# A change to a kernel

A Trainium2 kernel in raw Bass. Each change is traced through the code before it is run; then its result is given, and at the end why.

## The inputs

From the reference program:

~~~python
D_MODEL = 1024
BATCH = 1
SEQ = 512
DEPTH = 1
DEC_BATCH = 8
DEC_SEQ = 4
PAST_LEN = 2048
PAGE_SIZE = 128
HEAD_DIM = 64
ATTN_WIDTH = D_MODEL // 2
ATTN_HEADS = ATTN_WIDTH // HEAD_DIM
SSM_WIDTH = D_MODEL - ATTN_WIDTH
SSM_GROUP_CH = 16
SSM_GROUPS = SSM_WIDTH // SSM_GROUP_CH
SSM_STATE = 64
WINDOWS = (128, 512, 2048)
DILATIONS = (1, 4, 16)
MAX_WINDOW = 2048
N_BUCKETS = 32
MAX_EXACT = 16
BUCKET_MAX_DIST = 2048
N_EXPERT_GROUPS = 4
EXPERTS_PER_GROUP = 4
EXPERT_TOP_K = 2
D_EXPERT = 512
NORM_EPS = 1e-6
DT_MIN = 1e-3
DT_MAX = 1e-1
F32 = jnp.float32
kernel_name = "hymba_dilated_s5_hmoe_step"
~~~

The reference program's inputs, by name, type and shape:

~~~text
x_prompt: float32 [1, 512, 1024]
x_sample: float32 [8, 4, 1024]
c_prompt: float32 [1, 1024]
c_sample: float32 [8, 1024]
cache_k: float32 [1, 8, 2048, 8, 64]
cache_v: float32 [1, 8, 2048, 8, 64]
state_ssm_re: float32 [1, 8, 32, 64]
state_ssm_im: float32 [1, 8, 32, 64]
rel_bias: float32 [32, 8]
ada_w: float32 [1, 1024, 6144]
ada_b: float32 [1, 6144]
norm1_g: float32 [1, 1024]
w_in: float32 [1, 1024, 2048]
ssm_a_re: float32 [1, 32, 64]
ssm_a_im: float32 [1, 32, 64]
ssm_log_dt: float32 [1, 32]
ssm_b_re: float32 [1, 32, 64, 16]
ssm_b_im: float32 [1, 32, 64, 16]
ssm_c_re: float32 [1, 32, 16, 64]
ssm_c_im: float32 [1, 32, 16, 64]
ssm_d: float32 [1, 32, 16]
glu_a: float32 [1, 32, 16, 16]
glu_b: float32 [1, 32, 16, 16]
attn_out_g: float32 [1, 512]
ssm_out_g: float32 [1, 512]
w_out: float32 [1, 1024, 1024]
norm2_g: float32 [1, 1024]
router_g_w: float32 [1, 1024, 4]
router_g_b: float32 [1, 4]
router_e_w: float32 [1, 4, 1024, 4]
router_e_b: float32 [1, 4, 4]
w_gate: float32 [1, 4, 4, 1024, 512]
w_up: float32 [1, 4, 4, 1024, 512]
w_down: float32 [1, 4, 4, 512, 1024]
final_norm_g: float32 [1024]
~~~

## The kernel

This version passes the check below. Parts that the changes do not touch are left out, as marked.

~~~python
from contextlib import ExitStack
import numpy as np
import concourse.bass as bass
from concourse import mybir
F32 = mybir.dt.float32
U32 = mybir.dt.uint32
I32 = mybir.dt.int32
ALU = mybir.AluOpType
ACT = mybir.ActivationFunctionType
AX = mybir.AxisListType
P = 128
D = 1024
KD = D // P
SEQ = 512
NSEQ, TDEC = 8, 4
NS = NSEQ * TDEC
NTOK = SEQ + NS
TW = [P] * (SEQ // P) + [NS]
NT = len(TW)
QT = SEQ // P
# ... lines 21 to 25 left out
BUCKETS, MAX_EXACT = 32, 16
GRP, GC, ST = 32, 16, 64
STT = GRP * ST // P
CH = 128
NG, EPG = 4, 4
NE = NG * EPG
FE = 512
EPS = 1e-6
EXTRA = 8
NTILE = NE + EXTRA
NEG = -1.0e30
CROWS = [r for r in range(PAST) if r >= PAST - WINDOWS[1] or r % DILATIONS[2] < TDEC]
CK = len(CROWS)
CB = CK // P
DK = CK + NS
SLOT = 4096
# ... lines 42 to 92 left out
    cols, at = {}, 0
# ... lines 94 to 97 left out
    return np.concatenate(list(blocks.values()), axis=1), cols
# ... lines 99 to 112 left out
class Order:
    def __init__(self, eng, sem, base=0):
        self.eng, self.sem, self.n = eng, sem, base
    def __call__(self, ins):
        ins.then_inc(self.sem, 1)
        self.n += 1
        self.eng.wait_ge(self.sem, self.n)
# ... lines 120 to 123 left out
def _build(nc, I, O, ctx):
    B0 = 16512
    def at(name, shape, off, dt=F32):
        assert off % 32 == 0 and B0 + off + 4 * int(np.prod(shape[1:])) <= 229368, name
        return nc.alloc_sbuf_tensor_at(name, shape, dt, offset=B0 + off)
    def sem(name):
        return ctx.enter_context(nc.semaphore(name))
    RING, E, C, SM = 0, 65536, 98304, 98304 + 6656
    HT, QK, V, U = 106496, 123904, 141312, 151552
    TAB, W = 160256, 176640
# ... lines 134 to 138 left out
    ering = [at(f"ering{i}", [P, SLOT], RING + 16384 * i) for i in range(R2)]
# ... lines 140 to 142 left out
    def cst(name, rows=P):
        a, b = CCOL[name]
        return const[0:rows, a:b]
    sm_at = [SM]
    def small(name, cols, rows=P, dt=F32):
# ... lines 148 to 157 left out
    stat = small("stat", 64)
# ... lines 159 to 198 left out
    x2 = at("x2", [P, NT, D], QK)
    mod3P = at("mod3P", [P, 3, D], QK + 20480)
    mod3S = at("mod3S", [NS, 3, D], TAB)
# ... lines 202 to 205 left out
    rb = at("rb", [1, 20], W + 29312)
    rt_at = [TAB + 12288]
    def rt(name, shape, dt=F32):
        n = int(np.prod(shape[1:])) * 4
        if rt_at[0] <= W < rt_at[0] + n:
            rt_at[0] = W + 29440
        t = at(name, shape, rt_at[0], dt)
        rt_at[0] += (n + 31) // 32 * 32
        return t
    lg = rt("logits", [P, NT, 20])
    g4a, g4b, g4c = [rt(n, [P, NT, 4]) for n in ("g4a", "g4b", "g4c")]
    ghot = rt("ghot", [P, NT, 4])
    gmax, gsum = rt("gmax", [P, NT]), rt("gsum", [P, NT])
    e16 = rt("e16", [P, NT, NE])
    esel, o1, o2 = [rt(n, [P, NT, 4]) for n in ("esel", "o1", "o2")]
    v1, v2, w1, w2 = [rt(n, [P, NT]) for n in ("v1", "v2", "w1", "w2")]
    E1, E2, M = [rt(n, [P, NT, NE]) for n in ("E1", "E2", "M")]
    pos = rt("pos", [P, NT, NE])
    cnt, nx, xb, nx2 = [rt(n, [P, NE]) for n in ("cnt", "nx", "xb", "nx2")]
    slot = rt("slotrow", [P, NT, NE])
    sl = [rt("slot0", [P, NT]), rt("slot1", [P, NT])]
    ms = [rt("inslot0", [P, NT]), rt("inslot1", [P, NT])]
    td = rt("tile_dist", [P, NT, NTILE])
    tt = [rt("tile_tok0", [P, NT, NTILE]), rt("tile_tok1", [P, NT, NTILE])]
    tm = rt("tile_tmp", [P, NT, NTILE])
    slot1h = at("slot1h", [P, 2, NT, P], HT + 8192)
    gidx = rt("gidx", [P, NTILE], U32)
    sidx = rt("sidx", [P, 2, NT], U32)
# ... lines 234 to 239 stand in the diff
    a_s = at("a_s", [P, 2, FE], W + 16384)
    a_t = at("a_t", [P, 2, FE], W + 20480)
# ... lines 242 to 248 stand in the diff
    g_d = nc.dram_tensor("g_d", [HEADS, 640], F32).ap()
    h2_d = nc.dram_tensor("h2_d", [NTOK, D], F32).ap()
    y_d = nc.dram_tensor("y_d", [NTILE * P, D], F32).ap()
    made = {}
    def s(name):
        if name not in made:
            made[name] = sem("s_" + name)
        return made[name]
    rfull = [sem(f"ring_full{i}") for i in range(R1)]
    efull = [sem(f"ering_full{i}") for i in range(R2)]
    s_x = [sem(f"x_full{i}") for i in range(2)]
    s_modst = [sem(f"mod_stored{i}") for i in range(2)]
    s_toep = [sem(f"toep_full{i}") for i in range(2)]
# ... lines 262 to 268 stand in the diff
        eng.wait_ge(rfull[i % R1], 16 * (i // R1 + 1))
    def used(eng, i):
        if i < IT_WIN:
            eng.wait_ge(s("ada"), i + 1)
        elif i < IT_OH:
            it = i - IT_WIN
            if it == 2:
                eng.wait_ge(s("v"), NT)
            else:
                eng.wait_ge(s("z"), 8 * (it + 1 - (it > 2)))
        elif i == IT_OH:
            eng.wait_ge(s("dbp"), 1)
        elif i < IT_WO:
# ... lines 282 to 288 stand in the diff
    @block.sync
    def _(sp):
        for dst, srcd in ((const[:, :], I["const"]), (par[:, :], I["par"]), (cT[:, :, :], I["cT"]),
                          (ctab33[:, :], I["tab33"]), (ohp[:, :], I["oh_prompt"]),
                          (ct[0][:, :, :], I["ct_re"]), (ct[1][:, :, :], I["ct_im"]),
                          (adab[:, :], I["ada_b"]),
                          (ngain[:, 0, :], I["norm1_g"].partition_broadcast(NC)),
                          (ngain[:, 1, :], I["norm2_g"].partition_broadcast(NC))):
            sp.dma_start(dst, srcd).then_inc(s("init"), 16)
        ada_v = I["ada_w"].rearrange("(k p) n -> p k n", p=P)
        win_v = I["w_in"].rearrange("(k p) n -> p k n", p=P)
        wo_v = I["w_out"].rearrange("(k p) n -> p k n", p=P)
        def item(i):
            if i >= R1:
                used(sp, i - R1)
            r = ring[i % R1]
            if i < IT_WIN:
                c = i - IT_ADA
                dst, src = r[:, :].rearrange("p (k n) -> p k n", k=KD), ada_v[:, :, 512 * c:512 * (c + 1)]
            elif i < IT_OH:
                c = i - IT_WIN
                dst, src = r[:, :].rearrange("p (k n) -> p k n", k=KD), win_v[:, :, 512 * c:512 * (c + 1)]
            elif i == IT_OH:
                dst, src = r[0:BUCKETS + 1, 0:TDEC * DK], I["oh_decode"]
            elif i < IT_WO:
                g, m = divmod(i - IT_KV, 8)
                n = 4 * g + m % 4
                dst, src = r[:, 0:4 * CK], I["cache_v" if m >= 4 else "cache_k"][n]
            else:
                c = i - IT_WO
                dst, src = r[:, :].rearrange("p (k n) -> p k n", k=KD), wo_v[:, :, 512 * c:512 * (c + 1)]
            sp.dma_start(dst, src).then_inc(rfull[i % R1], 16)
        def x_tile(j):
            if j >= 2:
                sp.wait_ge(s("h"), j - 1)
            sp.dma_start(xt[0:TW[j], j % 2, :], I["x"][tok(j), :]).then_inc(s_x[j % 2], 16)
        for i in range(8):
            item(i)
        sp.wait_ge(s("tables"), 1)
# ... lines 328 to 331 left out
        for b in range(2):
            sp.wait_ge(s_modst[b], 16 * N_ADA // 2)
        sp.wait_ge(s("btT"), 8)
        sp.dma_start(modP[:, :, :], mod_d[0:1, 0:2 * D].rearrange("a (v n) -> (a v) n", v=2)
                     .partition_broadcast(P)).then_inc(s("modld"), 16)
# ... lines 337 to 343 left out
        sp.wait_ge(s("gluo"), QT + 1)
        sp.wait_ge(s("dOp"), NSEQ)
        sp.wait_ge(s("attS"), 1)
        sp.wait_ge(s("kvst"), 48)
        sp.dma_start(mod3P[:, :, :], mod_d[0:1, 2 * D:5 * D].rearrange("a (v n) -> (a v) n", v=3)
                     .partition_broadcast(P)).then_inc(s("mod3"), 16)
        for t in range(TDEC):
            sp.dma_start(mod3S[t:NS:TDEC, :, :], mod_d[1:NC, 2 * D:5 * D].rearrange("a (v n) -> a v n", v=3))\
              .then_inc(s("mod3"), 16)
        sp.wait_ge(s("attT"), NT)
        sp.wait_ge(s("ssmst"), 48)
        sp.dma_start(rw[:, :, :], I["router_w"]).then_inc(s("mod3"), 16)
        sp.dma_start(rb[:, :], I["router_b"]).then_inc(s("mod3"), 16)
        for j in range(NT):
            if j >= 2:
                sp.wait_ge(s("x2"), j - 1)
            sp.dma_start(xt3[0:TW[j], j % 2, :], I["x"][tok(j), :]).then_inc(s_x3[j % 2], 16)
        done = (s("egate"), s("eup"), s("ey"))
        def expert(e, u):
            for w, (name, k) in enumerate((("w_gate", KD), ("w_up", KD), ("w_down", FE // P))):
                yield (w, ering[3 * u + w][:, :].rearrange("p (k n) -> p k n", k=k),
                       I[name][bass.ds(e, 1)].rearrange("a (k p) n -> p (a k) n", p=P))
        for u in range(2):
            for w, dst, src in expert(u, u):
                m = 3 * u + w
                if m < R1:
                    used(sp, N_ITEMS - R1 + (m - N_ITEMS) % R1)
                if m >= 4:
                    sp.wait_ge(s("yp"), 4 * QT + 1)
                sp.dma_start(dst, src).then_inc(efull[m], 16)
        with sp.Fori(1, NE // 2) as i:
            for u in range(2):
                for w, dst, src in expert(2 * i + u, u):
# ... lines 377 to 388 stand in the diff
            sp.wait_ge(s_fst[b], 16 * ((NT - b + 1) // 2))
    @block.gpsimd
    def _(pool):
# ... lines 392 to 395 left out
        for half in range(2):
            for r in range(4):
                for b, src in enumerate((bbr, bbi)):
                    if half == 0 and r == 0 and b == 0:
                        pool.wait_ge(s("bbar"), 1)
                    rows = slice(64 * half, 64 * half + 64)
                    c0 = 32 * r + GC * half
                    ins = pool.tensor_copy(bpad[b][rows, r::4, c0:c0 + GC], src[rows, r::4, :])
                    o(ins)
        pool.sem_inc(s("bpad"), 1)
        for n, c in enumerate((2, 3, 8, 9)):
# ... lines 407 to 411 left out
        for j in range(NT):
            w = TW[j]
            pool.wait_ge(s("hA"), j + 1)
            sh = modP[:, 0, :] if j < QT else modS[:, 0, :]
# ... lines 416 to 426 left out
        for h in range(HEADS):
            if h >= 2:
                pool.wait_ge(s("S"), QT * (h - 1))
            pool.dma_start(toep[:, h % 2, :], bass.AP(g_d.tensor, 640 * h, [[1, P], [1, SEQ]]))\
                .then_inc(s_toep[h % 2], 16)
        pool.wait_ge(s("pt"), HEADS * QT)
        pool.wait_ge(s("pv"), HEADS * QT)
        pool.dma_start(glu[:, 0, :, :], I["glu_a"]).then_inc(s("glul"), 16)
        pool.dma_start(glu[:, 1, :, :], I["glu_b"]).then_inc(s("glul"), 16)
        o(pool.memset(qbd[:, :, :, :], 0.0))
        for h in range(HEADS):
            r = slice(64 * (h % 2), 64 * (h % 2) + 64)
            o(pool.tensor_copy(qbd[r, :, h // 2, TDEC * h:TDEC * (h + 1)],
                               qkT[r, h // 2, SEQ:NTOK].rearrange("p (n t) -> p n t", t=TDEC)))
        pool.sem_inc(s("qbd"), 1)
# ... lines 442 to 451 left out
        for i in range(16):
# ... lines 453 to 460 left out
            if k == QT - 1:
# ... lines 462 to 475 left out
        pool.dma_start(h0v(gr), I["h0_re"]).then_inc(s("h0"), 16)
        pool.dma_start(h0v(gi), I["h0_im"]).then_inc(s("h0"), 16)
# ... lines 478 to 502 left out
        for j in range(NT):
            w = TW[j]
            m3 = mod3P if j < QT else mod3S
            pool.wait_ge(s("wog"), j + 1)
            pool.wait_ge(s_x3[j % 2], 16 * (j // 2 + 1))
            o(pool.tensor_tensor(pt2[0:w, :], pt1[0:w, j % 2, :], m3[0:w, 0, :], ALU.mult))
            pool.tensor_tensor(x2[0:w, j, :], pt2[0:w, :], xt3[0:w, j % 2, :], ALU.add).then_inc(s("x2"), 1)
            pool.wait_ge(s("hA"), NT + j + 1)
            pool.tensor_tensor(h2[0:w, j % 2, :], h2[0:w, j % 2, :], m3[0:w, 1, :], ALU.add).then_inc(s("h"), 1)
            pool.wait_ge(s("h"), NT + j + 1)
            pool.dma_start(h2_d[tok(j), :], h2[0:w, j % 2, :]).then_inc(s_h2st[j % 2], 16)
# ... lines 514 to 536 stand in the diff
        def f(out, in_, func, **kw):
            return nc.scalar.activation(out, in_, func, **kw)
        act.wait_ge(s("init"), 160)
        f(cE[:, :, :], cT[:, :, :], ACT.Exp, scale=-1.0).then_inc(s("cexp"), 1)
# ... lines 541 to 545 left out
        f(pr[:, 6, :], pr[:, 4, :], ACT.Sin, scale=0.5).then_inc(s("sin"), 1)
        for c in range(N_ADA):
# ... lines 548 to 551 left out
            f(modsb[:, c % 2, :], ps[0:NC, c % 2, :], ACT.Copy, bias=1.0 if scale_row else 0.0)\
# ... lines 553 to 558 left out
            if c == 3:
                for n in range(8):
                    act.wait_ge(s("btT"), n + 1)
                    b, q = n // 4, n % 4
                    f(bt[b][:, 4 * q:4 * q + 4, :], ps[:, 2 + n % 2, :].rearrange("p (a b) -> p a b", a=4), ACT.Copy)\
# ... lines 564 to 566 left out
        for j in range(NT):
            w = TW[j]
            act.wait_ge(s_x[j % 2], 16 * (j // 2 + 1))
            f(ps[0:w, 6:8, :], xt[0:w, j % 2, :].rearrange("p (a b) -> p a b", a=2), ACT.Square,
              accum_out=stat[0:w, j:j + 1]).then_inc(s("sq"), 1)
            act.wait_ge(s("rin"), j + 1)
            f(stat[0:w, 16 + j:17 + j], stat[0:w, 8 + j:9 + j], ACT.Sqrt).then_inc(s("rt"), 1)
# ... lines 574 to 577 left out
        for z in range(12):
            kind, c = divmod(z, 4)
            act.wait_ge(s("z"), 2 * z + 1)
            dst = qkT[:, 4 * kind + c, 0:SEQ] if kind < 2 else uT[:, c, 0:SEQ]
            f(dst, ps[:, z % 2, :], ACT.Copy, scale=DH ** -0.5 if kind == 0 else 1.0).then_inc(s("za"), 1)
# ... lines 583 to 586 left out
        act.dma_start(O["v"][0:SEQ, :].rearrange("(j p) n -> p j n", p=P), vrow[:, 0:QT, :]).then_inc(s("kvst"), 16)
        act.dma_start(O["v"][SEQ:NTOK, :], vrow[0:NS, QT, :]).then_inc(s("kvst"), 16)
        for st in range(HEADS * QT):
# ... lines 590 to 595 left out
            f(Sb[:, st % 2, 0:m], ps[:, st % 2, 0:m], ACT.Exp, bias=stat[:, 26 + st % 2:27 + st % 2],
              accum_out=stat[:, 28 + st % 2:29 + st % 2]).then_inc(s("P"), 1)
# ... lines 598 to 600 left out
            f(PTs[:, st % 2, 0:m], ps[:, 2 + st % 2, 0:m], ACT.Copy).then_inc(s("ptr"), 1)
        def att_norm(j):
            w = TW[j]
            f(ps[0:w, 0, :], att[0:w, j, :], ACT.Square, accum_out=stat[0:w, j:j + 1]).then_inc(s("sq"), 1)
            act.wait_ge(s("rin"), NT + j + 1)
            f(stat[0:w, 16 + j:17 + j], stat[0:w, 8 + j:9 + j], ACT.Sqrt).then_inc(s("rt"), 1)
        act.wait_ge(s("att"), HEADS * QT)
        for j in range(QT):
            att_norm(j)
        def gelu(n, w):
# ... lines 611 to 613 left out
            f(th[:, :, 0:w], y2[:, :, 0:w], ACT.Tanh, scale=float(np.sqrt(2.0 / np.pi))).then_inc(s("gth"), 1)
            act.wait_ge(s("glut"), n + 1)
            f(th[:, :, 0:w], ps[:, 6, 0:4 * w].rearrange("p (a b) -> p a b", a=4), ACT.Tanh, scale=0.25)\
                .then_inc(s("gate"), 1)
        def dec_exp(g):
# ... lines 619 to 623 left out
            f(dPT[:, 4:7, :], ps[:, 3, 0:3 * P].rearrange("p (a b) -> p a b", a=3), ACT.Copy)
            f(dPT[0:NS, 7, :], ps[0:NS, 3, 3 * P:4 * P], ACT.Copy).then_inc(s("dPta"), 1)
# ... lines 626 to 631 left out
        gelu(4, NS)
        act.wait_ge(s("attS"), 1)
        att_norm(QT)
        act.wait_ge(s("ssin"), 1)
# ... lines 636 to 642 stand in the diff
            act.wait_ge(s("x2"), j + 1)
            if j >= 2:
                act.wait_ge(s("hTp"), 2 * (NT + j - 1))
                act.wait_ge(s_h2st[j % 2], 16 * (j // 2))
            f(h2[0:w, j % 2, :], x2[0:w, j, :], ACT.Square,
              accum_out=stat[0:w, j:j + 1]).then_inc(s("sq"), 1)
            act.wait_ge(s("rin"), 2 * NT + j + 1)
            f(stat[0:w, 16 + j:17 + j], stat[0:w, 8 + j:9 + j], ACT.Sqrt).then_inc(s("rt"), 1)
            act.wait_ge(s("hTp"), 2 * (NT + j) + 1)
            f(h2T[:, 0:4, tok(j)], ps[:, 6, 0:4 * w].rearrange("p (a b) -> p a b", a=4), ACT.Copy)\
                .then_inc(s("hTa"), 1)
        act.wait_ge(s("h"), 2 * NT)
        act.wait_ge(s("x2"), NT)
        act.dma_start(mod3P[:, 1, :], mod_d[0:1, 5 * D:6 * D].partition_broadcast(P)).then_inc(s("endld"), 16)
        for t in range(TDEC):
            act.dma_start(mod3S[t:NS:TDEC, 0, :], mod_d[1:NC, 5 * D:6 * D]).then_inc(s("endld"), 16)
        act.dma_start(fgain[:, :], I["final_g"].partition_broadcast(P)).then_inc(s("endld"), 16)
        act.wait_ge(s("gexpin"), 1)
# ... lines 661 to 674 stand in the diff
            f(ysb[:, u, 0:512], ps[:, 6, :], ACT.Copy).then_inc(s("eya"), 1)
# ... lines 676 to 694 stand in the diff
              accum_out=stat[0:w, j:j + 1]).then_inc(s("sq"), 1)
            act.wait_ge(s("rin"), 3 * NT + j + 1)
            f(stat[0:w, 16 + j:17 + j], stat[0:w, 8 + j:9 + j], ACT.Sqrt).then_inc(s("rt"), 1)
            act.wait_ge(s("fo"), j + 1)
            act.dma_start(O["y"][tok(j), :], fo[0:w, j % 2, :]).then_inc(s_fst[j % 2], 16)
    @block.vector
    def _(dve):
        o = Order(dve, s("dve_order"))
        v = nc.vector
        tt_, ts_, stt = v.tensor_tensor, v.tensor_scalar, v.scalar_tensor_tensor
        o(v.memset(stat[:, :], 1.0))
# ... lines 706 to 710 left out
        o(ts_(lam_re, pa("a_re"), -1e-4, None, ALU.min))
# ... lines 712 to 716 left out
        o(ts_(q_(7), q_(3), 1.0 / (2 * np.pi), big, ALU.mult, ALU.add))
        o(ts_(q_(7), q_(7), -big, None, ALU.add))
        o(stt(out=q_(4), in0=q_(7), scalar=-c1, in1=q_(3), op0=ALU.mult, op1=ALU.add))
        o(stt(out=q_(4), in0=q_(7), scalar=-(2 * np.pi - c1), in1=q_(4), op0=ALU.mult, op1=ALU.add))
        ts_(q_(4), q_(4), 3.1415925, -3.1415925, ALU.min, ALU.max).then_inc(s("phr"), 1)
# ... lines 722 to 781 left out
        def rstd(j, w, width, n):
            dve.wait_ge(s("sq"), n)
            ts_(stat[0:w, 8 + j:9 + j], stat[0:w, j:j + 1], 1.0 / width, EPS, ALU.mult, ALU.add).then_inc(s("rin"), 1)
            dve.wait_ge(s("rt"), n)
            o(v.reciprocal(stat[0:w, 56 + j:57 + j], stat[0:w, 16 + j:17 + j]))
# ... lines 787 to 800 left out
        def z_small(z):
            kind, c = divmod(z, 4)
            dve.wait_ge(s("z"), 2 * z + 2)
            dst = qkT[:, 4 * kind + c, SEQ:NTOK] if kind < 2 else uT[:, c, SEQ:NTOK]
            ts_(dst, ps[:, 6 + z % 2, 0:NS], DH ** -0.5 if kind == 0 else 1.0, None, ALU.mult).then_inc(s("zd"), 1)
# ... lines 806 to 819 left out
        def row_max(st):
# ... lines 821 to 824 left out
            ts_(stat[:, 26 + b:27 + b], stat[:, 24 + b:25 + b], -1.0, None, ALU.mult).then_inc(s("sm"), 1)
        def head_out(st):
# ... lines 827 to 829 left out
            v.reciprocal(stat[:, 30 + b:31 + b], stat[:, 28 + b:29 + b]).then_inc(s("rd"), 1)
# ... lines 831 to 839 left out
        def att_tile(j):
            w = TW[j]
            rstd(j, w, AW, NT + j + 1)
            ts_(att[0:w, j, :], att[0:w, j, :], stat[0:w, 56 + j:57 + j], None, ALU.mult).then_inc(s("attn"), 1)
# ... lines 844 to 871 left out
        def gelu_glu(n, w, t0):
            dve.wait_ge(s("yp"), 4 * n + 4 if n < QT else 4 * QT + 1)
# ... lines 874 to 883 left out
            dve.wait_ge(s("gate"), n + 1)
# ... lines 885 to 892 left out
        def dec_softmax(g):
# ... lines 894 to 902 left out
            ts_(dstat[:, 4:5], dstat[:, 2:3], -1.0, None, ALU.mult).then_inc(s("dSm"), 1)
# ... lines 904 to 910 left out
        def dec_out(g):
            dve.wait_ge(s("dOp"), 4 * (g + 1))
            stt(out=dO[:, g, :], in0=ps[:, 4, :], scalar=dstat[:, 6:7], in1=cst("headsel"),
# ... lines 914 to 931 left out
        v.tensor_copy(att[0:NS, QT, :], ps[0:NS, 4, :]).then_inc(s("attS"), 1)
        gelu_glu(QT, NS, SEQ)
        att_tile(QT)
        dve.wait_ge(s("gluo"), NT)
        ts_(dstat[:, 16:16 + NT], dstat[:, 8:8 + NT], 1.0 / (D - AW), EPS, ALU.mult, ALU.add).then_inc(s("ssin"), 1)
        dve.wait_ge(s("ssrt"), 1)
        o(v.reciprocal(rssm[:, 0:NT], dstat[:, 24:24 + NT]))
        o(v.memset(lg[:, :, :], 0.0))
        dve.wait_ge(s("mod3"), 112)
# ... lines 941 to 946 stand in the diff
        for j in range(NT):
            w = TW[j]
            m3 = mod3P if j < QT else mod3S
            join(j)
            rstd(j, w, D, 2 * NT + j + 1)
            stt(out=h2[0:w, j % 2, :], in0=x2[0:w, j, :], scalar=stat[0:w, 56 + j:57 + j], in1=m3[0:w, 2, :],
# ... lines 953 to 961 left out
        first = cst("first").unsqueeze(1).broadcast_to([P, NT, 4])
        def first_max(hot, vals, top, t1):
            o(v.tensor_reduce(top[:, :], vals, AX.X, ALU.max))
            o(tt_(t1[:, :, :], vals, b4(top), ALU.is_equal))
            o(tt_(t1[:, :, :], t1[:, :, :], first, ALU.mult))
            o(v.tensor_reduce(gmax[:, :], t1[:, :, :], AX.X, ALU.max))
# ... lines 968 to 970 left out
        o(tt_(ghot[:, :, :], ghot[:, :, :], b4(cst("valid")), ALU.mult))
# ... lines 972 to 974 left out
        o(v.tensor_reduce(esel[:, :, :], e16[:, :, :].rearrange("p j (g e) -> p j e g", g=NG), AX.X, ALU.add))
        first_max(o1, esel[:, :, :], v1, g4c)
        o(stt(out=esel[:, :, :], in0=o1[:, :, :], scalar=NEG, in1=esel[:, :, :], op0=ALU.mult, op1=ALU.add))
# ... lines 978 to 983 left out
        o(v.tensor_reduce(gsum[:, :], g4b[:, :, :], AX.X, ALU.add))
        dve.wait_ge(s("gapexp"), 1)
        o(ts_(w1[:, :], w2[:, :], 1.0, None, ALU.add))
        o(tt_(w1[:, :], w1[:, :], gsum[:, :], ALU.mult))
        o(v.reciprocal(w1[:, :], w1[:, :]))
        o(tt_(w2[:, :], w2[:, :], w1[:, :], ALU.mult))
        dve.wait_ge(s("posp"), 1)
        o(v.tensor_copy(pos[:, :, :], ps[:, 0, 0:NT * NE].rearrange("p (j e) -> p j e", j=NT)))
        o(v.tensor_copy(cnt[:, :], ps[:, 1, 0:NE]))
        o(ts_(nx[:, :], cnt[:, :], float(P), None, ALU.is_gt))
        for i in range(2, -(-NTOK // P)):
            o(stt(out=nx[:, :], in0=cnt[:, :], scalar=float(P * i), in1=nx[:, :], op0=ALU.is_gt, op1=ALU.add))
        o(v.tensor_tensor_scan(xb[:, :], cst("ones")[:, 0:NE], nx[:, :], 0.0, ALU.mult, ALU.add))
        o(tt_(xb[:, :], xb[:, :], nx[:, :], ALU.subtract))
        be = lambda a: a[:, :].unsqueeze(1).broadcast_to([P, EXTRA, NE])
        jb = cst("jidx").unsqueeze(2).broadcast_to([P, EXTRA, NE])
        o(tt_(eid8[:, :, :], be(xb), jb, ALU.subtract))
        o(tt_(eid9[:, :, :], eid8[:, :, :], be(nx), ALU.add))
        o(ts_(eid9[:, :, :], eid9[:, :, :], 0.0, None, ALU.is_gt))
# ... lines 1003 to 1009 stand in the diff
        o(tt_(slot[:, :, :], slot[:, :, :], bj(nx2), ALU.mult))
        o(tt_(slot[:, :, :], slot[:, :, :], pos[:, :, :], ALU.add))
        o(tt_(slot[:, :, :], slot[:, :, :], bj(cst("ebase")), ALU.add))
        tbb = cst("tbase").unsqueeze(1).broadcast_to([P, NT, NTILE])
        bt_ = lambda a: a[:, :].unsqueeze(2).broadcast_to([P, NT, NTILE])
        for k, E_ in enumerate((E1, E2)):
            o(tt_(e16[:, :, :], E_[:, :, :], slot[:, :, :], ALU.mult))
            o(v.tensor_reduce(sl[k][:, :], e16[:, :, :], AX.X, ALU.add))
            o(v.tensor_copy(sidx[:, k, :], sl[k][:, :]))
            o(tt_(td[:, :, :], tbb, bt_(sl[k]), ALU.subtract))
            o(ts_(tm[:, :, :], td[:, :, :], -float(P), None, ALU.is_gt))
            o(stt(out=tt[k][:, :, :], in0=td[:, :, :], scalar=0.0, in1=tm[:, :, :], op0=ALU.is_le, op1=ALU.mult))
            o(tt_(tm[:, :, :], tt[k][:, :, :], td[:, :, :], ALU.mult))
            o(v.tensor_reduce(ms[k][:, :], tm[:, :, :], AX.X, ALU.add))
            o(ts_(ms[k][:, :], ms[k][:, :], -1.0, None, ALU.mult))
            o(tt_(slot1h[:, k, :, :], cst("iota").unsqueeze(1).broadcast_to([P, NT, P]),
                  ms[k][:, :].unsqueeze(2).broadcast_to([P, NT, P]), ALU.is_equal))
            o(tt_(tt[k][:, :, :], tt[k][:, :, :], bt_(cst("tokid")), ALU.mult))
            ins = tt_(tt[k][:, :, :], tt[k][:, :, :], bt_(cst("valid")), ALU.mult)
# ... lines 1029 to 1037 stand in the diff
            dve.wait_ge(s("esilu"), t + 1)
# ... lines 1039 to 1068 stand in the diff
        mm = t_.matmul
        ident = cst("ident")
        def tr(out, in_):
            n = in_.shape[0]
            return mm(out, lhsT=in_, rhs=ident[0:n, 0:n], start=True, stop=True, is_transpose=True)
        pe.wait_ge(s("init"), 160)
        mm(ps[0:HEADS, 6, :], ctab33[:, :], ohp[:, 0:512], start=True, stop=True)
        mm(ps[0:HEADS, 7, 0:128], ctab33[:, :], ohp[:, 512:640], start=True, stop=True).then_inc(s("gp"), 1)
        pe.wait_ge(s("cs"), 1)
        for c in range(N_ADA):
# ... lines 1079 to 1081 left out
            mm(out, cst("ones", 1)[:, 0:NC], adab[:, 512 * c:512 * (c + 1)], start=True, stop=False)
            wait_item(pe, IT_ADA + c)
            r = ring[(IT_ADA + c) % R1]
            for k in range(KD):
                ins = mm(out, cS[:, k, :], r[:, 512 * k:512 * (k + 1)], start=False, stop=k == KD - 1)
# ... lines 1087 to 1114 left out
        for it in range(N_WIN):
# ... lines 1116 to 1152 left out
        def scores(st):
            h, qt = divmod(st, QT)
            rows = slice(64 * (h % 2), 64 * (h % 2) + 64)
# ... lines 1156 to 1194 left out
        pe.wait_ge(s("attTe"), QT)
# ... lines 1196 to 1198 left out
        def dec_item(m):
# ... lines 1200 to 1202 left out
            rows = slice(32 * n4, 32 * n4 + 32)
# ... lines 1204 to 1274 left out
        pe.wait_ge(s("gluo"), QT)
# ... lines 1276 to 1285 left out
        pe.wait_ge(s("yread"), QT)
# ... lines 1287 to 1293 left out
        s5_glu(QT, NS)
        att_t(QT)
# ... lines 1296 to 1299 left out
        def h2_t(j):
            w = TW[j]
# ... lines 1302 to 1305 left out
            for half in range(2):
                for c in range(4):
                    k = 4 * half + c
                    ins = tr(ps[:, 6 + half, w * c:w * (c + 1)], h2[0:w, j % 2, P * k:P * (k + 1)])
                ins.then_inc(s("hTp"), 1)
        def logits(j):
            w = TW[j]
# ... lines 1313 to 1315 left out
            mm(out, cst("ones", 1)[:, 0:w], rb[:, :], start=True, stop=False)
            for k in range(KD):
                ins = mm(out, h2T[:, k, tok(j)], rw[:, k, :], start=False, stop=k == KD - 1)
            ins.then_inc(s("lg"), 1)
# ... lines 1320 to 1335 stand in the diff
        h2_t(NT - 1)
        logits(NT - 1)
        pe.wait_ge(s("rM"), 1)
        for j in range(NT):
            for j2 in range(j + 1):
                mm(ps[:, 0, NE * j:NE * (j + 1)], cst("tri") if j2 == j else cst("ones"), M[:, j2, :],
                   start=j2 == 0, stop=j2 == j)
        for j in range(NT):
            ins = mm(ps[:, 1, 0:NE], cst("ones"), M[:, j, :], start=j == 0, stop=j == NT - 1)
        ins.then_inc(s("posp"), 1)
        pe.wait_ge(s("oneh"), 2)
        for k in range(2):
            for j in range(NT):
                ins = mm(ps[:, 2, 0:NTILE], slot1h[:, k, j, :], tt[k][:, j, :], start=k + j == 0,
                         stop=(k, j) == (1, NT - 1))
        ins.then_inc(s("idxp"), 1)
        def rows_t(t, u, wait_gather):
            pe.wait_ge(s_xg[u], wait_gather)
# ... lines 1354 to 1383 stand in the diff
                             start=c == 0, stop=c == 3)
# ... lines 1385 to 1399 stand in the diff
    x = {k: np.asarray(v) for k, v in inputs.items()}
    nc = bacc.Bacc("TRN2", target_bir_lowering=False, num_devices=1)
    def state(a):
        return np.ascontiguousarray(a.reshape((STT, P) + a.shape[2:]).swapaxes(0, 1))
    def channel(a):
        return np.ascontiguousarray(a.reshape(4, P).T)
    def blocks(a, n):
        g, r, c = a.shape
        out = np.zeros((g // n, n, r, n, c), a.dtype)
# ... lines 1409 to 1413 left out
           state(np.broadcast_to(x["ssm_log_dt"][0][:, None], (GRP, ST))),
           channel(x["ssm_d"][0].reshape(-1)), channel(x["attn_out_g"][0]), channel(x["ssm_out_g"][0]),
           state(x["ssm_b_re"][0]).reshape(P, -1), state(x["ssm_b_im"][0]).reshape(P, -1)]
    ck = x["cache_k"][0][:, CROWS]
    cv = x["cache_v"][0][:, CROWS]
    A = {
        "const": CONST,
        "par": np.concatenate(par, axis=1),
        "cT": c_all.reshape(NC, KD, P).transpose(2, 1, 0),
        "tab33": np.concatenate([x["rel_bias"], np.ones((1, HEADS), np.float32)]),
        "oh_prompt": OH_PROMPT, "oh_decode": OH_DECODE,
        "ct_re": blocks(x["ssm_c_re"][0].transpose(0, 2, 1), 2).transpose(1, 0, 2),
# ... lines 1426 to 1431 left out
        "x": np.concatenate([x["x_prompt"][0], x["x_sample"].reshape(NS, D)]),
# ... lines 1433 to 1435 left out
        "router_w": np.concatenate([x["router_g_w"][0], x["router_e_w"][0].transpose(1, 0, 2).reshape(D, NE)], axis=1)
        .reshape(KD, P, NG + NE).transpose(1, 0, 2),
        "router_b": np.concatenate([x["router_g_b"][0], x["router_e_b"][0].reshape(-1)])[None, :],
        "w_gate": x["w_gate"][0].reshape(NE, D, FE), "w_up": x["w_up"][0].reshape(NE, D, FE),
        "w_down": x["w_down"][0].reshape(NE, FE, D),
    }
    A = {k: np.ascontiguousarray(a) for k, a in A.items()}
    I = {k: nc.dram_tensor("in_" + k, a.shape, mybir.dt.from_np(a.dtype), kind="ExternalInput").ap()
         for k, a in A.items()}
    shapes = {"y": (NTOK, D), "kT": (AW, NTOK), "v": (NTOK, AW), "ssm_p": (P, 2, STT), "ssm_s": (P, 2 * STT * NSEQ)}
    O = {k: nc.dram_tensor("out_" + k, shp, F32, kind="ExternalOutput").ap() for k, shp in shapes.items()}
    build(nc, I, O)
    r = run_bass_kernel_spmd(nc, [{"in_" + k: a for k, a in A.items()}], core_ids=[0]).results[0]
    y, kT, v, sp, ss = (np.asarray(r["out_" + k]) for k in ("y", "kT", "v", "ssm_p", "ssm_s"))
    k = kT.T
    heads = lambda a, lead: np.ascontiguousarray(a.reshape(lead + (HEADS, DH)))
    sp = sp.transpose(1, 2, 0).reshape(2, 1, 1, GRP, ST)
# ... lines 1453 to 1458 left out
~~~

## The check

Each version is built for the chip and then run in the instruction-level simulator with its race detector on. The run must end, and the outputs must be finite and agree with the reference within bounds. A version can fail by a data race, a semaphore race, a deadlock, NaN or inf, wrong values, a read of memory that it has not written, or a refusal by the build. The simulator fills memory that was never written with NaN and refuses most reads of bytes that still belong to an earlier tile. The race detector takes semaphore waits and drains, with what follows from them, as order. Queue order serves between TensorE's matmuls and transposes, except in the row-tile case below; on another engine it does not order a compute instruction's write after an earlier compute instruction's read, whatever the distance. It also counts as data races, when nothing orders them, two engines on one PSUM bank and 32-partition quadrant, reads included; two matmuls from different row tiles of one tiling mode into one bank and quadrant; and two Pool instructions in which different Q7 cores both read or both write the same 16 partitions, the cores being counted from each operand's start partition. A wait on an engine's compute instruction covers its earlier compute instructions. Most reads of SBUF or PSUM bytes last written under another tensor's name are refused, padding included.

## Change 1, to the kernel above

~~~diff
--- before.py
+++ after.py
@@ -234,6 +234,7 @@
     eid8, eid9 = rt("eid8", [P, EXTRA, NE]), rt("eid9", [P, EXTRA, NE])
     eid = rt("eid", [P, EXTRA])
     eidi = rt("eidi", [P, EXTRA], I32)
+    xtot, npair = rt("extra_tiles", [P, 1]), rt("extra_pairs", [P, 1], I32)
     wk = [w1, w2]
     xg = at("xg", [P, 2, D], W)
     xgT = at("xgT", [P, 2, KD, P], W + 8192)
@@ -242,7 +243,7 @@
     aT = at("aT", [P, 2, 4, P], W + 24576)
     ysb = at("ysb", [P, 2, D], HT)
     fgain = at("fgain", [P, D], QK + 20480)
-    yg = at("yg", [P, 2, 2, D], W)
+    yg = at("yg", [P, NT, 2, D], RING)
     fo = at("fo", [P, 2, D], W + 16384)
     ps = nc.alloc_psum_tensor("ps", [P, 8, 512], F32)
     mod_d = nc.dram_tensor("mod_d", [NC, 6 * D], F32).ap()
@@ -262,7 +263,6 @@
     s_x3 = [sem(f"x3_full{i}") for i in range(2)]
     s_xg = [sem(f"xg_full{i}") for i in range(2)]
     s_yst = [sem(f"y_stored{i}") for i in range(2)]
-    s_yg = [sem(f"yg_full{i}") for i in range(2)]
     s_fst = [sem(f"out_stored{i}") for i in range(2)]
     s_h2st = [sem(f"h2_stored{i}") for i in range(2)]
     def wait_item(eng, i):
@@ -282,7 +282,7 @@
             g, c = divmod(i - IT_KV, 8)
             eng.wait_ge(s("dS") if c < 4 else s("dOp"), 4 * g + c % 4 + 1)
         else:
-            eng.wait_ge(s("wo"), NT)
+            eng.wait_ge(s("woS"), NT)
     def tok(j):
         return slice(j * P, j * P + TW[j])
     block = ctx.enter_context(nc.Block())
@@ -377,12 +377,14 @@
                     sp.wait_ge(done[w], 2 * i + (u - 1))
                     sp.dma_start(dst, src).then_inc(efull[3 * u + w], 16)
         sp.wait_ge(s("eid"), 1)
+        pairs = sp.value_load(npair[0:1, 0:1], min_val=0, max_val=EXTRA // 2)
         with sp.Fori(0, EXTRA // 2) as i:
-            for u in range(2):
-                e = sp.value_load(eidi[0:1, bass.ds(2 * i + u, 1)], min_val=0, max_val=NE - 1)
-                for w, dst, src in expert(e, u):
-                    sp.wait_ge(done[w], 2 * i + (NE + u - 1))
-                    sp.dma_start(dst, src).then_inc(efull[3 * u + w], 16)
+            with sp.If(pairs > i):
+                for u in range(2):
+                    e = sp.value_load(eidi[0:1, bass.ds(2 * i + u, 1)], min_val=0, max_val=NE - 1)
+                    for w, dst, src in expert(e, u):
+                        sp.wait_ge(done[w], 2 * i + (NE + u - 1))
+                        sp.dma_start(dst, src).then_inc(efull[3 * u + w], 16)
         sp.wait_ge(s("kvst"), 48)
         sp.wait_ge(s("ssmst"), 48)
         for b in range(2):
@@ -514,23 +516,35 @@
         pool.wait_ge(s_h2st[0], 48)
         pool.wait_ge(s_h2st[1], 32)
         pool.wait_ge(s("gidx"), 1)
-        for t in range(NTILE):
+        def gather(t):
             u = t % 2
             if t >= 2:
                 pool.wait_ge(s("xgp"), t - 1)
                 pool.wait_ge(s_xg[u], 16 * (t // 2))
             pool.indirect_dma_start(xg[:, u, :], None, h2_d, bass.IndirectOffsetOnAxis(ap=gidx[:, t:t + 1], axis=0))\
                 .then_inc(s_xg[u], 16)
+        for t in range(NE):
+            gather(t)
+        pool.wait_ge(s("eid"), 1)
+        pairs = pool.value_load(npair[0:1, 0:1], min_val=0, max_val=EXTRA // 2)
+        for i in range(EXTRA // 2):
+            with pool.If(pairs > i):
+                gather(NE + 2 * i)
+                gather(NE + 2 * i + 1)
         pool.wait_ge(s("y_all"), 1)
-        pool.wait_ge(s("xgp"), NTILE)
         for j in range(NT):
             w = TW[j]
             for k in range(2):
-                if j >= 2:
-                    pool.wait_ge(s("x3"), j - 1)
-                pool.indirect_dma_start(yg[0:w, j % 2, k, :], None, y_d,
+                pool.indirect_dma_start(yg[0:w, j, k, :], None, y_d,
                                         bass.IndirectOffsetOnAxis(ap=sidx[0:w, k, j:j + 1], axis=0))\
-                    .then_inc(s_yg[j % 2], 16)
+                    .then_inc(s("yg"), 16)
+        for j in range(NT):
+            w = TW[j]
+            g2 = mod3P[0:w, 1, :] if j < QT else mod3S[0:w, 0, :]
+            pool.wait_ge(s("endld"), 96)
+            pool.wait_ge(s("ysum"), j + 1)
+            a = yg[0:w, j, 0, :]
+            pool.tensor_tensor(a, a, g2, ALU.mult).then_inc(s("ygate"), 1)
     @block.scalar
     def _(act):
         o = Order(act, s("act_order"))
@@ -636,7 +650,7 @@
         f(dstat[:, 24:24 + NT], dstat[:, 16:16 + NT], ACT.Sqrt).then_inc(s("ssrt"), 1)
         for j in range(NT):
             w = TW[j]
-            act.wait_ge(s("wo"), j + 1)
+            act.wait_ge(s("woA"), j + 1)
             if j >= 2:
                 act.wait_ge(s("x2"), j - 1)
             f(pt1[0:w, j % 2, :].rearrange("p (a b) -> p a b", a=2), ps[0:w, 0:2, :], ACT.Copy).then_inc(s("woa"), 1)
@@ -661,14 +675,16 @@
         f(g4b[:, :, :], g4a[:, :, :], ACT.Exp).then_inc(s("gexp"), 1)
         act.wait_ge(s("gapin"), 1)
         f(w2[:, :], v2[:, :], ACT.Exp).then_inc(s("gapexp"), 1)
-        def tile(t, u):
+        def rows(t, u):
             act.wait_ge(s("xgp"), t + 1)
             f(xgT[:, u, 0:4, :], ps[:, 4, :].rearrange("p (a b) -> p a b", a=4), ACT.Copy).then_inc(s("xga"), 1)
+        def gate(t, u):
             act.wait_ge(s("egate"), t + 1)
             f(a_t[:, u, :], ps[:, u, :], ACT.Tanh, scale=0.5).then_inc(s("eth"), 1)
+        def hidden(t, u):
             act.wait_ge(s("aTp"), t + 1)
             f(aT[:, u, :, :], ps[:, u, :].rearrange("p (a b) -> p a b", a=4), ACT.Copy).then_inc(s("aTe"), 1)
-        def finish_tile(t, u, dst, waity):
+        def finish(t, u, dst, waity):
             act.wait_ge(s("ey"), t + 1)
             if waity is not None:
                 act.wait_ge(s_yst[u], waity)
@@ -676,19 +692,51 @@
             act.wait_ge(s("eya"), t + 1)
             act.wait_ge(s("eyd"), t + 1)
             act.dma_start(dst, ysb[:, u, :]).then_inc(s_yst[u], 16)
+        def y_tile(t):
+            return y_d.rearrange("(t p) n -> t p n", p=P)[bass.ds(t, 1)].rearrange("t p n -> (t p) n")
+        rows(0, 0)
+        gate(0, 0)
+        rows(1, 1)
+        for t in (1, 2):
+            u = t % 2
+            gate(t, u)
+            hidden(t - 1, 1 - u)
+            rows(t + 1, 1 - u)
+            finish(t - 1, 1 - u, y_d[P * (t - 1):P * t, :], None)
+        with act.Fori(1, NE // 2 - 1) as i:
+            for u in (1, 0):
+                t = 2 * i + (2 - u)
+                gate(t, u)
+                hidden(2 * i + (1 - u), 1 - u)
+                rows(2 * i + (3 - u), 1 - u)
+                finish(2 * i + (1 - u), 1 - u, y_tile(2 * i + (1 - u)), 16 * i)
+        gate(NE - 1, 1)
+        hidden(NE - 2, 0)
+        finish(NE - 2, 0, y_tile(NE - 2), 16 * (NE // 2 - 1))
+        hidden(NE - 1, 1)
+        finish(NE - 1, 1, y_tile(NE - 1), 16 * (NE // 2 - 1))
+        act.wait_ge(s("eid"), 1)
+        pairs = act.value_load(npair[0:1, 0:1], min_val=0, max_val=EXTRA // 2)
+        with act.Fori(0, EXTRA // 2) as i:
+            with act.If(pairs > i):
+                rows(2 * i + NE, 0)
+                gate(2 * i + NE, 0)
+                rows(2 * i + (NE + 1), 1)
+                gate(2 * i + (NE + 1), 1)
+                for u in range(2):
+                    hidden(2 * i + (NE + u), u)
+                    finish(2 * i + (NE + u), u, y_tile(2 * i + (NE + u)), 16 * i + 16 * (NE // 2))
         for u in range(2):
-            tile(u, u)
-            finish_tile(u, u, y_d[P * u:P * (u + 1), :], None)
-        with act.Fori(1, NTILE // 2) as i:
-            for u in range(2):
-                tile(2 * i + u, u)
-                finish_tile(2 * i + u, u,
-                            y_d.rearrange("(t p) n -> t p n", p=P)[bass.ds(2 * i + u, 1)]
-                            .rearrange("t p n -> (t p) n"), 16 * i)
-        for u in range(2):
-            act.wait_ge(s_yst[u], 16 * NTILE // 2)
+            act.wait_ge(s_yst[u], 16 * pairs + 16 * (NE // 2))
         act.sem_inc(s("y_all"), 1)
-        for j in range(NT):
+        for n in range(NT + 2):
+            if n < NT:
+                j, w = n, TW[n]
+                act.wait_ge(s("yg"), 32 * (j + 1))
+                f(yg[0:w, j, 0, :], yg[0:w, j, 0, :], ACT.Copy, scale=w1[0:w, j:j + 1]).then_inc(s("yw"), 1)
+            if n < 2:
+                continue
+            j = n - 2
             w = TW[j]
             act.wait_ge(s("x3"), j + 1)
             f(ps[0:w, 0:2, :], x2[0:w, j, :].rearrange("p (a b) -> p a b", a=2), ACT.Square,
@@ -941,6 +989,7 @@
         def join(j):
             w = TW[j]
             dve.wait_ge(s("woa"), j + 1)
+            dve.wait_ge(s("woS"), j + 1)
             a = pt1[0:w, j % 2, :].rearrange("p (a b) -> p a b", a=2)
             stt(out=a, in0=ps[0:w, 2:4, :], scalar=rssm[0:w, j:j + 1], in1=a, op0=ALU.mult, op1=ALU.add)\
                 .then_inc(s("wog"), 1)
@@ -1003,7 +1052,11 @@
         o(stt(out=eid9[:, :, :], in0=eid8[:, :, :], scalar=0.0, in1=eid9[:, :, :], op0=ALU.is_le, op1=ALU.mult))
         o(tt_(eid9[:, :, :], eid9[:, :, :], be(cst("eidx")), ALU.mult))
         o(v.tensor_reduce(eid[:, :], eid9[:, :, :], AX.X, ALU.add))
-        v.tensor_copy(eidi[:, :], eid[:, :]).then_inc(s("eid"), 1)
+        o(v.tensor_copy(eidi[:, :], eid[:, :]))
+        o(v.tensor_reduce(xtot[:, :], nx[:, :], AX.X, ALU.add))
+        o(ts_(eid[:, 0:EXTRA // 2], cst("jidx")[:, 0:EXTRA:2], xtot[:, 0:1], None, ALU.is_lt))
+        o(v.tensor_reduce(xtot[:, :], eid[:, 0:EXTRA // 2], AX.X, ALU.add))
+        v.tensor_copy(npair[:, :], xtot[:, :]).then_inc(s("eid"), 1)
         o(stt(out=nx2[:, :], in0=xb[:, :], scalar=float(P), in1=cst("exbase"), op0=ALU.mult, op1=ALU.add))
         bj = lambda a: a[:, :].unsqueeze(1).broadcast_to([P, NT, NE])
         o(ts_(slot[:, :, :], pos[:, :, :], float(P), None, ALU.is_ge))
@@ -1029,9 +1082,10 @@
             ins.then_inc(s("oneh"), 1)
         dve.wait_ge(s("idxp"), 1)
         v.tensor_copy(gidx[:, :], ps[:, 2, 0:NTILE]).then_inc(s("gidx"), 1)
-        def tile(t, u, wait_store):
+        def rows(t, u):
             dve.wait_ge(s("xgp"), t + 1)
             v.tensor_copy(xgT[:, u, 4:8, :], ps[:, 5, :].rearrange("p (a b) -> p a b", a=4)).then_inc(s("xgd"), 1)
+        def hidden(t, u):
             dve.wait_ge(s("eth"), t + 1)
             stt(out=a_s[:, u, :], in0=a_t[:, u, :], scalar=1.0, in1=ps[:, u, :], op0=ALU.add, op1=ALU.mult)\
                 .then_inc(s("esilu"), 1)
@@ -1039,30 +1093,55 @@
             dve.wait_ge(s("eup"), t + 1)
             stt(out=a_t[:, u, :], in0=a_s[:, u, :], scalar=0.5, in1=ps[:, 2 + u, :], op0=ALU.mult, op1=ALU.mult)\
                 .then_inc(s("ahid"), 1)
+        def finish(t, u, wait_store):
             dve.wait_ge(s("ey"), t + 1)
             if wait_store is not None:
                 dve.wait_ge(s_yst[u], wait_store)
             v.tensor_copy(ysb[:, u, 512:1024], ps[:, 7, :]).then_inc(s("eyd"), 1)
-        for u in range(2):
-            tile(u, u, None)
-        with dve.Fori(1, NTILE // 2) as i:
-            for u in range(2):
-                tile(2 * i + u, u, 16 * i)
-        dve.wait_ge(s("endld"), 96)
-        for j in range(NT):
-            w = TW[j]
-            g2 = mod3P[0:w, 1, :] if j < QT else mod3S[0:w, 0, :]
-            dve.wait_ge(s_yg[j % 2], 32 * (j // 2 + 1))
-            a, b = yg[0:w, j % 2, 0, :], yg[0:w, j % 2, 1, :]
-            o(ts_(a, a, w1[0:w, j:j + 1], None, ALU.mult))
-            o(stt(out=a, in0=b, scalar=w2[0:w, j:j + 1], in1=a, op0=ALU.mult, op1=ALU.add))
-            o(tt_(a, a, g2, ALU.mult))
-            tt_(x2[0:w, j, :], x2[0:w, j, :], a, ALU.add).then_inc(s("x3"), 1)
-            rstd(j, w, D, 3 * NT + j + 1)
-            if j >= 2:
-                dve.wait_ge(s_fst[j % 2], 16 * (j // 2))
-            stt(out=fo[0:w, j % 2, :], in0=x2[0:w, j, :], scalar=stat[0:w, 56 + j:57 + j], in1=fgain[0:w, :],
-                op0=ALU.mult, op1=ALU.mult).then_inc(s("fo"), 1)
+        rows(0, 0)
+        hidden(0, 0)
+        rows(1, 1)
+        for t in (1, 2):
+            u = t % 2
+            hidden(t, u)
+            rows(t + 1, 1 - u)
+            finish(t - 1, 1 - u, None)
+        with dve.Fori(1, NE // 2 - 1) as i:
+            for u in (1, 0):
+                hidden(2 * i + (2 - u), u)
+                rows(2 * i + (3 - u), 1 - u)
+                finish(2 * i + (1 - u), 1 - u, 16 * i)
+        hidden(NE - 1, 1)
+        finish(NE - 2, 0, 16 * (NE // 2 - 1))
+        finish(NE - 1, 1, 16 * (NE // 2 - 1))
+        dve.wait_ge(s("eid"), 1)
+        pairs = dve.value_load(npair[0:1, 0:1], min_val=0, max_val=EXTRA // 2)
+        with dve.Fori(0, EXTRA // 2) as i:
+            with dve.If(pairs > i):
+                for u in range(2):
+                    rows(2 * i + (NE + u), u)
+                    if u:
+                        hidden(2 * i + NE, 0)
+                hidden(2 * i + (NE + 1), 1)
+                for u in range(2):
+                    finish(2 * i + (NE + u), u, 16 * i + 16 * (NE // 2))
+        for n in range(NT + 2):
+            if n < NT:
+                j, w = n, TW[n]
+                dve.wait_ge(s("yw"), j + 1)
+                a, b = yg[0:w, j, 0, :], yg[0:w, j, 1, :]
+                stt(out=a, in0=b, scalar=w2[0:w, j:j + 1], in1=a, op0=ALU.mult, op1=ALU.add).then_inc(s("ysum"), 1)
+            if 1 <= n <= NT:
+                j, w = n - 1, TW[n - 1]
+                dve.wait_ge(s("ygate"), j + 1)
+                tt_(x2[0:w, j, :], x2[0:w, j, :], yg[0:w, j, 0, :], ALU.add).then_inc(s("x3"), 1)
+            if n >= 2:
+                j, w = n - 2, TW[n - 2]
+                rstd(j, w, D, 3 * NT + j + 1)
+                if j >= 2:
+                    dve.wait_ge(s_fst[j % 2], 16 * (j // 2))
+                stt(out=fo[0:w, j % 2, :], in0=x2[0:w, j, :], scalar=stat[0:w, 56 + j:57 + j], in1=fgain[0:w, :],
+                    op0=ALU.mult, op1=ALU.mult).then_inc(s("fo"), 1)
     @block.tensor
     def _(pe):
         t_ = nc.tensor
@@ -1320,16 +1399,15 @@
         pe.wait_ge(s("mod3"), 112)
         for j in range(NT):
             w = TW[j]
-            if j:
-                pe.wait_ge(s("woa"), j)
-                pe.wait_ge(s("wog"), j)
-            for half in range(2):
+            for half, (left, made_) in enumerate(((s("woa"), s("woA")), (s("wog"), s("woS")))):
+                if j:
+                    pe.wait_ge(left, j)
                 for n in range(2):
                     r = ring[(IT_WO + n) % R1]
                     for k in range(4 * half, 4 * half + 4):
                         ins = mm(ps[0:w, 2 * half + n, :], mixT[:, k, tok(j)], r[:, 512 * k:512 * (k + 1)],
                                  start=k % 4 == 0, stop=k % 4 == 3)
-            ins.then_inc(s("wo"), 1)
+                ins.then_inc(made_, 1)
             if j:
                 h2_t(j - 1)
                 logits(j - 1)
@@ -1354,30 +1432,31 @@
             for c in range(KD):
                 ins = tr(ps[:, 4 + c // 4, P * (c % 4):P * (c % 4 + 1)], xg[:, u, P * c:P * (c + 1)])
             ins.then_inc(s("xgp"), 1)
-        def tile(t, u, turn, nxt, old=True):
-            pe.wait_ge(s("xga"), t + 1)
-            pe.wait_ge(s("xgd"), t + 1)
-            if old:
-                pe.wait_ge(s("aTe"), t - 1)
-            for w, bank in ((0, u), (1, 2 + u)):
-                pe.wait_ge(efull[3 * u + w], 16 * turn)
-                r = ering[3 * u + w]
-                for k in range(KD):
-                    ins = mm(ps[:, bank, :], xgT[:, u, k, :], r[:, 512 * k:512 * (k + 1)],
-                             start=k == 0, stop=k == KD - 1)
-                ins.then_inc(s("egate") if w == 0 else s("eup"), 1)
-            if nxt is not None:
-                rows_t(t + 1, 1 - u, nxt)
+        def weights(w, u, turn):
+            pe.wait_ge(efull[3 * u + w], 16 * turn)
+            return ering[3 * u + w]
+        def half_in(t, u, w, turn, old=True):
+            if w == 0:
+                pe.wait_ge(s("xga"), t + 1)
+                pe.wait_ge(s("xgd"), t + 1)
+                if old:
+                    pe.wait_ge(s("aTe"), t - 1)
+            r = weights(w, u, turn)
+            for k in range(KD):
+                ins = mm(ps[:, 2 * w + u, :], xgT[:, u, k, :], r[:, 512 * k:512 * (k + 1)],
+                         start=k == 0, stop=k == KD - 1)
+            ins.then_inc(s("egate") if w == 0 else s("eup"), 1)
+        def hidden_t(t, u):
             pe.wait_ge(s("ahid"), t + 1)
             for c in range(4):
                 ins = tr(ps[:, u, P * c:P * (c + 1)], a_t[:, u, P * c:P * (c + 1)])
             ins.then_inc(s("aTp"), 1)
+        def down(t, u, turn, old=True):
             pe.wait_ge(s("aTe"), t + 1)
             if old:
                 pe.wait_ge(s("eya"), t)
                 pe.wait_ge(s("eyd"), t)
-            pe.wait_ge(efull[3 * u + 2], 16 * turn)
-            r = ering[3 * u + 2]
+            r = weights(2, u, turn)
             for n in range(2):
                 for c in range(4):
                     ins = mm(ps[:, 6 + n, :], aT[:, u, c, :], r[:, D * c + 512 * n:D * c + 512 * (n + 1)],
@@ -1385,15 +1464,45 @@
             ins.then_inc(s("ey"), 1)
         pe.wait_ge(s("gidx"), 1)
         rows_t(0, 0, 16)
-        tile(0, 0, 1, 16, old=False)
-        pe.wait_ge(s("eya"), 1)
-        pe.wait_ge(s("eyd"), 1)
-        tile(1, 1, 1, 32, old=False)
-        with pe.Fori(1, NTILE // 2 - 1) as i:
-            tile(2 * i, 0, i + 1, 16 * i + 16)
-            tile(2 * i + 1, 1, i + 1, 16 * i + 32)
-        tile(NTILE - 2, 0, NTILE // 2, 16 * (NTILE // 2))
-        tile(NTILE - 1, 1, NTILE // 2, None)
+        half_in(0, 0, 0, 1, old=False)
+        half_in(0, 0, 1, 1)
+        rows_t(1, 1, 16)
+        for t in (1, 2):
+            u = t % 2
+            half_in(t, u, 0, 1 + t // 2, old=t >= 2)
+            hidden_t(t - 1, 1 - u)
+            half_in(t, u, 1, 1 + t // 2)
+            rows_t(t + 1, 1 - u, 32)
+            down(t - 1, 1 - u, 1, old=t >= 2)
+        with pe.Fori(1, NE // 2 - 1) as i:
+            for u in (1, 0):
+                t = 2 * i + (2 - u)
+                half_in(t, u, 0, i + (2 - u))
+                hidden_t(2 * i + (1 - u), 1 - u)
+                half_in(t, u, 1, i + (2 - u))
+                rows_t(2 * i + (3 - u), 1 - u, 16 * i + 32)
+                down(2 * i + (1 - u), 1 - u, i + 1)
+        half_in(NE - 1, 1, 0, NE // 2)
+        hidden_t(NE - 2, 0)
+        half_in(NE - 1, 1, 1, NE // 2)
+        down(NE - 2, 0, NE // 2)
+        hidden_t(NE - 1, 1)
+        down(NE - 1, 1, NE // 2)
+        pe.wait_ge(s("eid"), 1)
+        pairs = pe.value_load(npair[0:1, 0:1], min_val=0, max_val=EXTRA // 2)
+        with pe.Fori(0, EXTRA // 2) as i:
+            with pe.If(pairs > i):
+                t, turn = 2 * i + NE, i + (NE // 2 + 1)
+                rows_t(t, 0, 16 * i + 16 * (NE // 2 + 1))
+                half_in(t, 0, 0, turn)
+                half_in(t, 0, 1, turn)
+                rows_t(t + 1, 1, 16 * i + 16 * (NE // 2 + 1))
+                half_in(t + 1, 1, 0, turn)
+                hidden_t(t, 0)
+                half_in(t + 1, 1, 1, turn)
+                down(t, 0, turn)
+                hidden_t(t + 1, 1)
+                down(t + 1, 1, turn)
 def kernel(**inputs):
     import concourse.bacc as bacc
     from concourse.bass_utils import run_bass_kernel_spmd
~~~

### Trace

1. Hunks in order.
 - `xtot`, `npair` are added to the `rt` area.
 - `yg` moves from `W` to `RING` with NT slots, and `s_yg[2]` goes.
 - `used` waits on `woS`.
 - sync puts the extra tiles under `If(pairs > i)`.
 - pool splits its gathers into 16 plus pairs, issues ten `yg` gathers on `s("yg")`, and takes over the gate multiply (`ysum`, `ygate`).
 - scalar waits on `woA`, has a skewed tile schedule, and makes the `yw` product.
 - vector: `join` waits on `woS`, the pair count is computed, the tile schedule is skewed and so is the tail.
 - tensor: `wo` is split into `woA` (banks 0,1) and `woS` (banks 2,3), and the expert loop is skewed (banks 0-7).

2. Space. `rt` starts at 172544. Up to `td` it reaches 176608; `tt0` would cross W=176640 and jumps to 206080. Then tt0, tt1, tm take 1440 (207520), gidx 96, sidx 64 (207680), eid8 and eid9 1024 (208704), eid and eidi 64, the new pair 64: 208832. The limit is 229368-16512 = 212856, so it fits. `yg` is 5·2·1024·4 = 40960 bytes from RING, over `ering[0..2]`.

3. May `yg` overwrite expert weights still in use? Pool waits `y_all`, which follows the last stores, which follow `ey`, which follows every weight matmul. The tensor engine awaited each `efull`, so no load is in flight. Each `yg` row read, `[0:w]`, is written by a gather under that name.

4. Pair count. `nx` sums to at most 8 (1088 assignments, cap 544 per expert). `jidx[0:8:2] < xtot`, taking `jidx` as 0..7 (its definition is left out), counts ceil(xtot/2). Every intermediate step passes through `o(...)`, so rewriting `eid` after the `eidi` copy is ordered. Each engine waits `eid` ≥ 1 before its `value_load`. All five use the same condition, so increments and waits agree. Unwritten tiles of `y_d` have no slot in `sidx`.

5. `wo` split. For tile j, banks 0,1 are rewritten after `woa` ≥ j, banks 2,3 after `wog` ≥ j. Scalar reads banks 0,1 after `woA`; vector reads banks 2,3 after both `woa` and `woS`. The ring refill waits `woS` ≥ 5, the last matmul of both halves. No bank is shared.

6. Expert schedule, deadlock question. Tensor at t=1: gate(1), hidden_t(0), up(1), rows(2), down(0). gate(1) needs `xga`,`xgd` ≥ 2: scalar issues rows(0), gate(0), rows(1), and vector rows(0), hidden(0), rows(1). hidden_t(0) needs `ahid` 1, which needs `eup` 1, already issued. down(0) needs `aTe` 1, from scalar's hidden(0) after gate(1). Middle trip i=3: tensor handles gate(7), down(6) turn 4, gate(8) turn 5, down(7) turn 4; rows(8), rows(9) wait 80 = five gathers per slot, correct. Last trip i=6 reaches gate(14), rows(15), wait 128. The sync queue must pass down(t-1), waiting `ey` ≥ t-2, before gate(t); tile t-3 is finished by then. No cycle.

7. Expert buffers. Gate bank u is rewritten after `aTe` ≥ t-1, so scalar's read of tile t-2 is over, and vector's reads precede `ahid`. Banks 4,5 are rewritten after `xga`,`xgd` of the previous tile. Banks 6,7 wait `eya`,`eyd` ≥ t. `a_t[u]` is rewritten after `egate` t+1, behind hidden_t(t-2) in tensor order. `aT[u]` is rewritten after `aTp` t+1, behind down(t-2). `ysb`: tiles 2,3 wait 16, tiles 12,13 wait 96, tile 14 waits 112, tile 16 waits 128. All equal the earlier stores in that slot.

8. Extra pair i=0. rows(16) waits 144 on `s_xg[0]`, nine gathers; turn is 9, and sync's load of expert 16 is the ninth in slot 0. Scalar and vector both finish rows(17) before hidden(16), and tensor's hidden_t(16) sits after gate(17). Final wait `16 * pairs + 128` matches all stores. This closes.

9. Final gathers. Pool runs for j in 0..4, k in 0..1: `indirect_dma_start(yg[0:w, j, k, :], ...)` with `.then_inc(s("yg"), 16)`, and nothing waits between them. Scalar does `act.wait_ge(s("yg"), 32 * (j + 1))` and then reads `yg[0:w, j, 0, :]`. Does 32 mean that gathers (0,0) and (0,1) have landed? The Trainium skill's DMA page says that a DMA's 16 is up to sixteen separate +1 writes from engines that finish independently, that two DMAs through one engine are not ordered at completion, and that with several in flight on one semaphore a wait can pass on a later DMA's increments. Here up to ten are in flight, 160 in total. Fifteen from (0,0), fifteen from (0,1) and two from (1,0) make 32 while rows of (0,0) are still missing. The same holds for 64, 96 and 128; only 160 is unambiguous.

10. Was there protection before? `s_yg[j % 2]` held just the two gathers of one j, with `x3` ≥ j-1 awaited before the next pair on that semaphore, so each wait was the full sum of everything issued. The diff removes the `x3` wait and the second semaphore. Other shared counts printed, such as `endld` 96, `mod3` 112 and `init` 160, are full totals; `s_xg[u]` is awaited before reuse. Nothing closes this one.

11. Rest of the tail. `yw`, then `ysum`, then `ygate`, then `x3` form a chain on each `yg` slot. Pool's gate input is covered by `endld` 96. `fo` slots wait `s_fst`. Scalar's Square writes banks 0,1 after `x3`, long after their last readers. Only the start of the chain is loose.

12. Weighing. The new expert pipeline and pair counts hold. The ambiguous `s("yg")` waits stand on every schedule as waits that different increments can meet. The early read of `yg` is their possible data consequence, and the semaphore fault is the one met first. The forecast is a semaphore race at scalar's first `yg` wait; a detector that treats gathers of one queue as ordered would be the way to a pass.

Verdict before the run: it fails with a semaphore race (chance of passing: 12 in 100).

### Result

The version failed with a semaphore race.

~~~text
SemaphoreRace: Activation (I-2023) waits for semaphore $174 s_yg >= 32, which can be met by Pool (I-1320) (incremented it to 16), Pool (I-1323) (incremented it to 32) and also by Pool (I-1344) (incremented it to 144), Pool (I-1347) (incremented it to 160): on hardware the wait may pass after either.
~~~

## Trying a fix

Step 9 found it: `$174 s_yg` is `s("yg")`. Activation I-2023 is the `yg` wait for 32; Pool I-1320 and I-1323 bring 16 and 32, I-1344 and I-1347 bring 144 and 160. Each tile needs its own semaphore whose whole total is 32.

~~~diff
--- before.py
+++ after.py
@@ -263,4 +263,5 @@
     s_x3 = [sem(f"x3_full{i}") for i in range(2)]
     s_xg = [sem(f"xg_full{i}") for i in range(2)]
+    s_yg = [sem(f"yg_full{j}") for j in range(NT)]
     s_yst = [sem(f"y_stored{i}") for i in range(2)]
     s_fst = [sem(f"out_stored{i}") for i in range(2)]
@@ -538,5 +539,5 @@
                 pool.indirect_dma_start(yg[0:w, j, k, :], None, y_d,
                                         bass.IndirectOffsetOnAxis(ap=sidx[0:w, k, j:j + 1], axis=0))\
-                    .then_inc(s("yg"), 16)
+                    .then_inc(s_yg[j], 16)
         for j in range(NT):
             w = TW[j]
@@ -733,5 +734,5 @@
             if n < NT:
                 j, w = n, TW[n]
-                act.wait_ge(s("yg"), 32 * (j + 1))
+                act.wait_ge(s_yg[j], 32)
                 f(yg[0:w, j, 0, :], yg[0:w, j, 0, :], ACT.Copy, scale=w1[0:w, j:j + 1]).then_inc(s("yw"), 1)
             if n < 2:
~~~

Each semaphore now receives exactly two increments of 16, so its wait for 32 needs both gathers of its tile, and vector inherits that through `yw`. All ten gathers may still be in flight. No buffer moves. Four more semaphores are allocated; numbers above 174 leave room below 256, though reserved ones are not printed. The main risk is a second fault in the new tail or the conditional pairs, which the first message may have hidden. Chance of passing: 85 in 100.

The patched version passed the check.

The run confirms that one semaphore per tile removes the race and that the rest of the change passes with it; it was not run on a chip. The patch cures the fault: each wait for 32 is now the whole total of its semaphore. It adds no wait between gathers and gives up no overlap and no part of the change, only four more semaphores. The printed code shows no other place to mend.

## Why change 1 failed

The deciding rule is on the Trainium skill's DMA page: a DMA's 16 is up to sixteen separate +1 writes from engines that finish independently, so DMAs in flight on one semaphore can fill each other's count. Before the change, two semaphores and the `x3` wait kept each count whole. A chip could be harmed too: `f(yg[0:w, j, 0, :], ...)` could read rows that have not arrived (not run on a chip).

The trace in hindsight. The forecast was right, and by the real cause. Steps 9 and 10 decided it, and both hold. The totals in step 10 recount as 6·16 = 96, 7·16 = 112 and 10·16 = 160.

Step 8 misnames one thing: its "expert 16" is tile 16, whose expert is read from `eidi`, since the experts run from 0 to 15. The space sum 208832, the five gathers behind 80 and the nine behind 144 also recount.

Step 4 assumed the values of `jidx`, whose definition is left out, and said so. Its remark that unwritten tiles of `y_d` have no slot in `sidx` was not tested by the failure; the patched version passes, which agrees with it, though how many pairs ran, and so whether any tile stayed unwritten, is not printed. The failure settles step 12's doubt: the detector does not treat the gathers of one queue as ordered in completion.

To carry over. When a change moves several in-flight DMAs onto one semaphore or drops the wait between them, compare each wait with the sum of all increments that can have been made by then, those it counts included. An increment beyond the wait's count may be left out of the sum if it is ordered after the wait, or after the increments that the wait counts. A wait for less than the sum that remains does not say which DMA has landed.
